# A change to a kernel

A Trainium2 kernel in raw Bass. Each change is traced through the code before it is run; then its result is given, and at the end why.

## The inputs

From the reference program:

~~~python
D_MODEL = 1024
BATCH = 1
SEQ = 256
DEPTH = 2
GRID_W = 64
NA_HEADS = 8
NA_HEAD_DIM = 64
NA_WIDTH = NA_HEADS * NA_HEAD_DIM
NA_WIN_ROWS = 8
NA_WIN_COLS = 16
NA_COL_BLOCK = NA_WIN_COLS
NA_KEY_COL_BLOCK = 2 * NA_WIN_COLS
DIFF_HEADS = 4
DIFF_HEAD_DIM = 64
DIFF_QK_WIDTH = DIFF_HEADS * 2 * DIFF_HEAD_DIM
DIFF_V_WIDTH = DIFF_HEADS * 2 * DIFF_HEAD_DIM
MLA_HEADS = 8
MLA_NOPE_DIM = 64
MLA_ROPE_DIM = 32
MLA_V_DIM = 64
MLA_Q_RANK = 384
MLA_KV_RANK = 256
MLA_WIDTH = MLA_HEADS * MLA_V_DIM
N_BRANCH = 3
BRANCH_WIDTH = 512
D_IN = 3 * NA_WIDTH + 2 * DIFF_QK_WIDTH + DIFF_V_WIDTH + MLA_Q_RANK + MLA_KV_RANK + MLA_ROPE_DIM + N_BRANCH * D_MODEL
D_FF = -(-8 * D_MODEL // (3 * 256)) * 256
ROPE_THETA = 500000.0
DIFF_ROT_DIM = DIFF_HEAD_DIM // 4
Q_BLOCK = 128
DN_ALPHA = (2 * DEPTH) ** 0.25
DN_BETA = (8 * DEPTH) ** -0.25
LN_EPS = 1e-5
RMS_EPS = 1e-6
CHUNK = 128
N_HEADS = 8
N_KV_HEADS = 2
HEAD_DIM = 64
GQA_GROUP = N_HEADS // N_KV_HEADS
SG_HEADS = 8
CONV_W = 3
def setup_inputs(seed=0):
    out = dict(first_inputs(seed))
    for name, value in second_inputs(seed + 1).items():
        if name != "x":
            out[name + "_2"] = value
    return out
def setup_inputs(seed=0):
    import zlib
    import numpy as np
    out = dict(_drawn_inputs(seed))
    spreads = {}
    factors = {'b_gate': 8.0,
     'na_rpb': 8.0,
     'diff_subln_g': 8.0,
     'mla_q_norm_g': 8.0,
     'mla_kv_norm_g': 8.0,
     'w_mla_qb': 3.157,
     'k_norm_g_2': 2.686,
     'sg_norm_g_2': 3.865,
     'conv_b_2': 3.826}
    for name, (base, spread) in spreads.items():
        noise = np.random.default_rng([zlib.crc32(name.encode()), seed]).standard_normal(out[name].shape)
        drawn = base * np.exp(spread * noise) if base else spread * noise
        out[name] = __import__('jax').numpy.asarray(drawn.astype(out[name].dtype))
    for name, factor in factors.items():
        out[name] = (out[name] * factor).astype(out[name].dtype)
    return out
~~~

## The kernel

This version passes the check below. Parts that the changes do not touch are left out, as marked.

~~~python
from contextlib import ExitStack
from collections import defaultdict, namedtuple
from itertools import chain
import math
import concourse.bass as bass
from concourse import mybir
F32 = mybir.dt.float32
F32R = mybir.dt.float32r
BF16 = mybir.dt.bfloat16
ALU = mybir.AluOpType
ACT = mybir.ActivationFunctionType
AX = mybir.AxisListType
P = 128
S = 256
# ... lines 15 to 17 left out
SPLIT = 4
# ... lines 19 to 21 left out
NSTEP = FF // FC
# ... lines 23 to 31 left out
SBUF = (
    ("raw", [P, RING, PIECE], F32), ("whi", [P, SPLIT, PIECE], F32R), ("wlo", [P, SPLIT, PIECE], F32R),
    ("x", [P, 2, D], F32), ("xT", [P, 8, 2, S], F32R),
    ("aTh", [P, 4, S], F32R), ("aTl", [P, 4, S], F32R), ("bTh", [P, 5, S], F32R), ("bTl", [P, 5, S], F32R),
    ("proj", [P, 2, PROJ], F32), ("gate", [P, 2, 2 * D], F32), ("vec", [P, 2 * D], F32),
    ("rpb", [P, 8, 2, S], F32), ("qk", [P, 2, 2 * S], F32), ("prob", [P, 4, 2, S], F32),
    ("probT", [P, 2, 2 * S], F32), ("ident", [P, P], F32),
    ("rope", [P, 2, 112], F32), ("half", [P, 16], F32), ("small", [P, 64], F32),
    ("bn", [P, 2, 2, 6], F32), ("mv", [P, 2, 2], F32), ("rs", [P, 8, 2], F32), ("ri", [P, 8, 2], F32),
    ("negm", [P, 4, 2, 2], F32), ("pcol", [P, 32], F32), ("lamc", [P, 2], F32),
)
SEMS = (
    "raw0", "raw1", "raw2",
    "w_hi", "w_lo", "w_used",
    "th0_sum",
    "free0", "free1", "free2",
    "x_in", "x_in2", "par", "vec", "lay", "gate_b", "gate_b2", "ln_in", "stored",
    "init",
    "dve_step", "act_step", "pool_step",
    "moments", "rstd",
    "normed",
    "x_sq", "x_root", "qk_sq", "qk_root", "vv_sq", "vv_root", "out_sq", "out_root",
    "turned", "turn_hi", "turn_lo",
    "gate_tanh", "merged",
    "rotated", "subln", "lam", "lam_exp",
# ... lines 57 to 64 stand in the diff
Kernel = namedtuple("Kernel", "nc t out m s raws free size first after call bank halves seen")
class Count(defaultdict):
    def __init__(self):
        super().__init__(int)
    def up(self, name, n=1):
        self[name] += n
        return self[name]
def ffn_names(b, L):
    seq = [((b, L, "up", c), (PIECE, PIECE)) for c in range(b)]
    for c in range(b, NSTEP):
        seq += [((b, L, "up", c), (PIECE, PIECE)), ((b, L, "dn", c - b), (PIECE,))]
    return seq + [((b, L, "dn", c), (PIECE,)) for c in range(NSTEP - b, NSTEP)]
def gemm_names():
    seq = []
    for L in range(DEPTH):
        seq += [((1, L, "n", j), (PIECE, PIECE)) for j in range(3)]
        seq += [((1, L, "d", j), (PIECE, PIECE)) for j in range(2)]
        seq += [((1, L, "lq"), (4 * MLA_Q,) * 2), ((1, L, "lkv"), (4 * (MLA_KV + MLA_R),) * 2)]
        seq += [((1, L, "d", 2), (PIECE, PIECE))]
        seq += [((1, L, "g", 0, j), (PIECE, PIECE)) for j in range(2)]
# ... lines 85 to 93 left out
    for L in range(DEPTH):
# ... lines 95 to 100 left out
def build(nc, t, out):
    first, after, call, size = {}, {}, {}, []
    for name, pieces in gemm_names():
        first[name], after[name], call[name] = len(size), len(size) + len(pieces), len(call) + 1
        size += pieces
    with ExitStack() as ctx:
        sb = [ctx.enter_context(nc.sbuf_tensor(name, shape, dt)) for name, shape, dt in SBUF]
        ps = ctx.enter_context(nc.psum_tensor("ps", [P, 8, 512], F32))
        named = dict(zip([n for n, _, _ in SBUF], sb))
        flat = named["rpb"][:].rearrange("p a b c -> p (a b c)")
        m = Tensors(*sb, ps, ps[:, 4:8, :].rearrange("p (t n) w -> p t (n w)", t=2),
                    flat[:, 0:NSTEP * 16].rearrange("p (c f k) -> p c f k", c=NSTEP, f=4),
                    flat[:, D:2 * D].rearrange("p (h q) -> p h q", h=8), flat[:, 2 * D:2 * D + 640], named["xT"][:, :, 0, :], named["xT"][:, :, 1, :])
        s = Sems(*[ctx.enter_context(nc.semaphore(name)) for name in SEMS])
        k = Kernel(nc, t, out, m, s, (s.raw0, s.raw1, s.raw2), (s.free0, s.free1, s.free2), size, first, after, call,
# ... lines 116 to 121 left out
def sync_program(k):
# ... lines 123 to 170 left out
    for L in range(DEPTH):
# ... lines 172 to 217 left out
    for L in range(DEPTH):
# ... lines 219 to 229 left out
        if L + 1 < DEPTH:
            SP.wait_ge(s.conv_up, 2 * NSTEP * L + 2)
# ... lines 232 to 236 left out
def pool_program(k):
    PO, t, m, s = k.nc.gpsimd, k.t, k.m, k.s
    n = Count()
    def rsqrt(sem, dst, hv, mul, eps, out=None):
        PO.wait_ge(sem, n.up(sem.name))
        PO.tensor_scalar(dst, dst, mul, eps, ALU.mult, ALU.add).then_inc(s.pool_step, 1)
        PO.wait_ge(s.pool_step, n.up("step"))
        PO.tensor_tensor(dst, dst, hv, ALU.pow).then_inc(out or s.rstd, 1)
    def rsqrt_moment(th):
        PO.wait_ge(s.moments, n.up("moments"))
        dst = m.small[:, th:th + 1]
        PO.tensor_scalar(dst, m.mv[:, th, 1:2], 1.0, LN_EPS, ALU.mult, ALU.add).then_inc(s.pool_step, 1)
# ... lines 249 to 257 left out
    def rope_tables(L):
# ... lines 259 to 261 left out
        else:
            PO.dma_start(m.cw, t["conv"][0]).then_inc(s.conv_w, 16)
# ... lines 264 to 271 left out
        o.then_inc(s.tables, 1)
    load_bias(0)
    for L in range(DEPTH):
# ... lines 275 to 293 left out
    for L in range(DEPTH):
# ... lines 295 to 305 left out
        if L + 1 < DEPTH:
            PO.wait_ge(s.conv_sum, 2 * NSTEP * (L + 1))
            PO.dma_start(m.cw, t["conv"][L + 1]).then_inc(s.conv_w, 16)
def tensor_program(k):
    PE, m, s = k.nc.tensor, k.m, k.s
    ps = m.ps
    n = Count()
    def gemm(name, kts, outs, width, stat, first=True, last=True, toff=0, ths=(0, 1), parts=None, before=None):
        i0 = k.first[name]
# ... lines 315 to 319 left out
        for th in ths:
            kt = 0
            for i, c in enumerate(kts):
                if parts is not None and i not in parts:
                    kt += c
                    continue
                hi, lo = views[i]
                if th == 0:
                    PE.wait_ge(s.w_lo, i0 + i + 1)
                for j in range(c):
                    if before:
                        before(th, kt)
                    ah = stat[0][:, toff + kt, th * P:(th + 1) * P]
                    al = stat[1][:, toff + kt, th * P:(th + 1) * P]
                    for b, o in enumerate(outs(th)):
                        PE.matmul(o, ah, hi[:, j, b], start=first and kt == 0, stop=False)
                    for b, o in enumerate(outs(th)):
                        PE.matmul(o, ah, lo[:, j, b], start=False, stop=False)
                    for b, o in enumerate(outs(th)):
                        mm = PE.matmul(o, al, hi[:, j, b], start=False, stop=last and j == c - 1 and i == len(kts) - 1)
                    kt += 1
                    if th == 0 and i == len(kts) - 1 and j == c - 1:
                        mm.then_inc(s.th0_sum, 1)
# ... lines 343 to 349 stand in the diff
                slot, j, end = (i0 + kt // 4) % SPLIT, kt % 4, kt == 7
                before(pair, kt)
                if pair == 0 and j == 0:
                    PE.wait_ge(s.w_lo, i0 + kt // 4 + 1)
# ... lines 354 to 369 stand in the diff
                    mm.then_inc(s.w_used, 1)
                    n.up("pieces")
    def wide(banks, width):
        return lambda th: [ps[:, banks[th], 0:width]]
    def narrow(th):
        return [ps[:, 4 + 2 * th + b, :] for b in range(2)]
    xT, aT, bT = (m.xTh, m.xTl), (m.aTh, m.aTl), (m.bTh, m.bTl)
    def x_cols(kt, th):
        return m.x[:, th, kt * P:(kt + 1) * P]
    def gate_cols(kt, th):
        return m.gate[:, th, kt * P:(kt + 1) * P]
    def turn_quarter(src, th, n4):
        bank = ps[:, 4 + 2 * th + n4, :].rearrange("p (k s) -> p k s", k=4)
        for kt in range(4):
            mm = PE.transpose(bank[:, kt, :], src(4 * n4 + kt, th), m.ident[:])
        mm.then_inc(s.turned, 1)
        return n.up("turn_lo")
    def turn_x(th, n4, ready=None):
        if ready:
            bank, nth = k.bank[ready, th]
# ... lines 390 to 394 left out
        if kt in (0, 4):
# ... lines 396 to 404 left out
    def half(name, th, kts, width, stat, toff=0, before=None):
        i0, b = k.first[name], next_bank(name, th)
        o, kt = ps[:, b, 0:width], 0
        for i, count in enumerate(kts):
            hi, lo = [x[:, (i0 + i) % SPLIT, 0:count * width].rearrange("p (k w) -> p k w", k=count)
# ... lines 410 to 412 left out
            for j in range(count):
                if before:
                    before(th, kt)
                ah, al = [x[:, toff + kt, th * P:(th + 1) * P] for x in stat]
                end = j == count - 1 and i == len(kts) - 1
                PE.matmul(o, ah, hi[:, j, :], start=kt == 0, stop=False)
                PE.matmul(o, ah, lo[:, j, :], start=False, stop=False)
                mm = PE.matmul(o, al, hi[:, j, :], start=False, stop=end)
                kt += 1
                if th == 0 and end:
# ... lines 423 to 426 left out
                if end:
                    k.halves.append((name, th))
                yield width
    def chunk(name, kts, width, stat, toff=0, before=None):
        return chain(*[half(name, th, kts, width, stat, toff, before) for th in range(2)])
# ... lines 432 to 465 left out
    def turn_probs(p0, i, buf):
# ... lines 467 to 470 left out
        for kt in range(2):
            for th in range(2):
                mm = PE.transpose(b[:, kt, th * P:(th + 1) * P], m.prob[:, buf, th, kt * P:(kt + 1) * P], m.ident[:])
# ... lines 474 to 478 left out
        for kt in range(2):
# ... lines 480 to 506 left out
    for L in range(DEPTH):
        def cols(*name):
            return chunk((1, L, *name), (4, 4), 512, xT)
        def branch(i, j, stat, before=None):
            return chunk((1, L, "b", i, j), (4,), 512, stat, before=before)
# ... lines 512 to 520 left out
        for i, (j, th, before) in enumerate(((0, 0, x_ready), (1, 0, x_ready_turn), (0, 1, x_ready), (1, 1, None))):
            for width in half((1, L, "n", j), th, (4, 4), 512, xT, before=before):
# ... lines 523 to 526 left out
        steps = chain(cols("n", 2), cols("d", 0), cols("d", 1), chunk((1, L, "lq"), (4, 4), MLA_Q, xT),
                      chunk((1, L, "lkv"), (4, 4), MLA_KV + MLA_R, xT), cols("d", 2))
# ... lines 529 to 570 left out
        def pairs_ready(m0):
            def ready(th, kt):
                if th == 0:
                    PE.wait_ge(s.pair_out, m0 + kt + 1)
            return ready
        steps = [cols("g", 0, 1)]
        steps += [chunk((1, L, "q", j), (3,), 384, bT, before=latent_ready) for j in range(2)]
        steps += [chunk((1, L, "kv", j), (2,), 512, bT, toff=3, before=latent_ready) for j in range(2)]
# ... lines 579 to 658 left out
        ready = pairs_ready(m0)
        def half_done(th, kt):
            ready(th, kt)
            if (th, kt) == (1, 0):
                mark((1, L, "w", "first"))
# ... lines 664 to 692 left out
        for i, (j, th, before) in enumerate(((0, 0, merged_ready), (1, 0, None), (0, 1, merged_ready), (1, 1, w_turn))):
            for width in half((1, L, "w", j), th, (4, 4), 512, xT, before=before):
                pass
            mark((1, L, "w", 3 + i))
        def h_turn(ths=(0, 1)):
            b = ps[:, 2, :].rearrange("p (k s) -> p k s", k=2)
            PE.wait_ge(s.hidden, n.up("hidden"))
# ... lines 700 to 702 left out
            mm.then_inc(s.h_turned, 1)
        end = NSTEP - 1
        def up(c, ths=(0, 1), parts=None, before=None):
            gemm((1, L, "up", c), (4, 4), wide((0, 1), 2 * FC), 2 * FC, xT, ths=ths, parts=parts, before=before)
        def down(c, ths=(0, 1), before=None):
            gemm((1, L, "dn", c), (2,), narrow, 512, aT, first=c == 0, last=c == NSTEP - 1, toff=c % 2 * 2,
                 ths=ths, before=before)
        def up_turn(th, kt):
            if kt == 0:
                bank_free(th)
            if (th, kt) == (0, 7):
                turn_x(1, 0)
            if (th, kt) == (1, 0):
                turn_x(1, 1)
            x_ready(th, kt)
        def h_ready():
            PE.wait_ge(s.h_lo, n.up("h_lo"))
        def last_turn(th, kt):
            if kt == 2:
                h_turn((0,))
        up(0, before=up_turn)
        PE.wait_ge(s.hidden, n.up("hidden"))
        up(1, (0,))
        bank_free(2)
        h_turn()
        up(1, (1,))
# ... lines 729 to 745 stand in the diff
        up(end, (1,), (0,), before=last_turn)
        h_ready()
        down(end, (0,))
        up(end, (1,), (1,))
        def last_half_turn(th, kt):
            if kt == 1:
                h_turn((1,))
        def first_x_turn(th, kt):
            if kt == 1:
                turn_x(0, 0)
        down(end - 1, (1,), last_half_turn)
        h_ready()
        down(end, (1,), first_x_turn)
        turn_x(0, 1)
    for L in range(DEPTH):
        def x_ready_turn(th, kt):
            x_ready(th, kt)
            if kt in ((1, 2), (5, 6))[L == 0]:
                turn_x(1, kt - (1, 5)[L == 0])
        for i, (name, kts, width, th, before) in enumerate((("q", (4, 4), 512, 0, x_ready), ("k", (8,), 256, 0, x_ready_turn),
                                                            ("q", (4, 4), 512, 1, x_ready), ("k", (8,), 256, 1, None))):
            for kt, _ in enumerate(half((2, L, name), th, kts, width, xT, before=before)):
# ... lines 768 to 777 left out
        for i, _ in enumerate(chunk((2, L, "vv"), (4, 4), 512, xT)):
# ... lines 779 to 785 left out
        def sg_mix(gh):
            b = next_bank((2, L, "m", gh), 0)
            PE.wait_ge(s.sg_in, L + 1)
# ... lines 789 to 791 left out
            mm.then_inc(s.sg_mixed, 1)
# ... lines 793 to 809 left out
        fill = filler((2, L, "at"), chain(chunk((2, L, "u"), (4, 4), 512, xT), sg_mix(0), sg_mix(1), sg_turn(0), sg_turn(1),
                                          *[chunk((2, L, "s", j), (4,), 512, bT, before=sg_ready) for j in range(2)]), 1000)
        def turn_outputs(kts, b):
# ... lines 813 to 816 left out
            mm.then_inc(s.o_turned, 1)
        def turn_weights(i):
# ... lines 819 to 821 left out
            for kt in range(2):
                for th in range(2):
                    mm = PE.transpose(ps[:, 5, kt * S + th * P:kt * S + (th + 1) * P],
                                      m.prob[:, i % 4, th, kt * P:(kt + 1) * P], m.ident[:])
            mm.then_inc(s.probs_turned, 1)
        fill(0, 0)
        for g in range(5):
# ... lines 829 to 833 left out
            if g < 4:
                PE.wait_ge(s.qk_out, g0 + g + 1)
                PE.wait_ge(s.exped, h0 + 2 * g)
                for th in range(2):
                    for j in range(2):
                        rows = slice(64 * j, 64 * j + 64)
# ... lines 840 to 868 left out
        def outputs_ready(th, kt):
            if th == 0 and kt < 2:
                PE.wait_ge(s.o_lo, 2 * L + kt + 1)
# ... lines 872 to 874 left out
        for i, (j, th, before) in enumerate(((0, 0, outputs_ready), (1, 0, None), (0, 1, out_turn), (1, 1, None))):
            for _ in half((2, L, "a", j), th, (4,), 512, aT, before=before):
                pass
            mark((2, L, "a", i))
        def conv_turn():
            PE.wait_ge(s.conv_up, 2 * NSTEP * L + 2)
            turned = ps[:, 4:6, :].rearrange("p b (f s) -> p (b f) s", f=2)
            for f in range(4):
                for th in range(2):
                    mm = PE.transpose(turned[:, f, th * P:(th + 1) * P],
                                      m.proj[:, 0, th * 512 + f * P:th * 512 + (f + 1) * P], m.ident[:])
            mm.then_inc(s.h_turned, 1)
            n.up("h_turned")
        def root_turn():
            PE.wait_ge(s.x_root, 4 * L + 4)
            for th in range(2):
                mm = PE.transpose(ps[:, 6, th * P:(th + 1) * P], m.small[:, 28 + th:29 + th].broadcast_to([P, P]), m.ident[:])
            mm.then_inc(s.h_turned, 1)
            n.up("h_turned")
        def up(c, before=None):
            gemm((2, L, "up", c), (4, 4), wide((0, 1), 2 * FC), 2 * FC, xT, before=before)
        def up_features(c):
            def ready(pair, kt):
                if kt == 0 and c == 1 and pair:
                    PE.wait_ge(s.conv_up, 2 * NSTEP * L + 2)
# ... lines 900 to 909 stand in the diff
            gemm((2, L, "dn", c), (2,), narrow, 512, aT, first=c == 0, last=c == NSTEP - 1, toff=c % 2 * 2, ths=(th,),
                 before=before)
        def up_turn(th, kt):
            if kt == 0:
                bank_free(th)
            if (th, kt) in ((0, 2), (0, 4)):
                n4 = kt // 2 - 1
                turn_x(1, n4, (2, L, "a", n4))
            x_ready(th, kt)
        def down_turn(th, kt):
            if kt == 1:
                for n4 in range(2):
                    turn_x(0, n4)
        up(0, before=up_turn)
        up_features(1)
        for c in range(2, NSTEP):
            up_features(c)
            for th in range(2):
                down(c - 2, th)
        for c in (NSTEP - 2, NSTEP - 1):
            down(c, 0)
            down(c, 1, down_turn if c == NSTEP - 1 and L + 1 < DEPTH else None)
def scalar_program(k):
    AC, t, m, s = k.nc.scalar, k.t, k.m, k.s
    ps = m.ps
    n = Count()
    def split_to(pieces):
        while n["split"] < min(pieces, len(k.size)):
# ... lines 938 to 942 left out
            AC.activation(m.whi[:, i % SPLIT, 0:w], m.raw[:, slot, 0:w], ACT.Copy).then_inc(s.w_hi, 1)
    def split(times=1):
        split_to(n["split"] + times)
    def turn_hi_quarter(th, n4, scale=1.0):
        AC.wait_ge(s.turned, n.up("turned"))
        AC.activation(m.xTh[:, 4 * n4:4 * n4 + 4, th * P:(th + 1) * P],
                      ps[:, 4 + 2 * th + n4, :].rearrange("p (k s) -> p k s", k=4), ACT.Copy,
# ... lines 950 to 953 left out
    def turn_hi_gains(th, n4, col):
        AC.wait_ge(s.turned, n.up("turned"))
        for kt in range(4):
            a = AC.activation(m.xTh[:, 4 * n4 + kt, th * P:(th + 1) * P], ps[:, 4 + 2 * th + n4, kt * P:(kt + 1) * P], ACT.Copy,
                              scale=m.pcol[:, col + 4 * n4 + kt:col + 4 * n4 + kt + 1])
        a.then_inc(s.turn_hi, 1)
    def wait_sum(name, th):
        if th:
            AC.wait_ge(s.w_used, k.after[name])
        else:
            AC.wait_ge(s.th0_sum, k.call[name])
    def evict(name, th):
        L, kind = name[1:3]
# ... lines 967 to 969 left out
        if kind in ("q", "k") and name[0] == 2:
            wait_sum(name, th)
            AC.wait_ge(s.x_root, 4 * L + th + 1)
            if kind == "q":
                dst, src = [v.rearrange("p (j g d) -> p j g d", j=2, g=4) for v in (m.gate[:, th, 0:512], o)]
                AC.activation(m.proj[:, th, 0:512].rearrange("p (g j d) -> p j g d", j=2, g=4), src, ACT.Copy, scale=root)
            else:
                dst, src = m.gate[:, th, 512:640], o[:, 0:P]
                AC.activation(m.proj[:, th, 512:768], o[:, 0:256], ACT.Copy, scale=root)
            AC.activation(dst, src, ACT.Square, scale=root).then_inc(free, 1)
            return
        if kind == "vv":
# ... lines 982 to 985 left out
            AC.activation(m.gate[:, th, 640:1152], v, ACT.Square).then_inc(s.vv_squared, 1)
# ... lines 987 to 992 left out
        if kind == "t":
            AC.wait_ge(s.turned, n.up("turned"))
            for i in range(2):
                kt = 2 * name[3] + i
                AC.activation(m.bTh[:, kt, :], o[:, i * S:(i + 1) * S], ACT.Copy,
                              scale=m.pcol[:, 4 + kt:5 + kt]).then_inc(s.turn_hi, 1)
        if kind in ("n", "d"):
# ... lines 1000 to 1002 left out
            AC.activation(m.proj[:, th, c0:c0 + 512], o, ACT.Copy, scale=scale).then_inc(free, 1)
        if kind in ("lq", "lkv"):
# ... lines 1005 to 1009 left out
            AC.activation(m.proj[:, th, c0:c0 + width], o[:, 0:width], ACT.Copy).then_inc(free, 1)
# ... lines 1011 to 1014 left out
        if kind == "q":
            wait_sum(name, th)
            AC.activation(m.proj[:, th, name[3] * 384:name[3] * 384 + 384], o[:, 0:384], ACT.Copy).then_inc(free, 1)
        if kind == "kv":
            c0 = 768 + name[3] * 384
            wait_sum(name, th)
            AC.activation(m.proj[:, th, c0:c0 + 384].rearrange("p (h e) -> p h e", e=96)[:, :, 0:64],
                          o.rearrange("p (h e) -> p h e", e=P)[:, :, 0:64], ACT.Copy).then_inc(s.k_out, 1)
# ... lines 1023 to 1033 left out
    def exp_pair(h0, p_free, g, scale, biased=False):
        for h in (2 * g, 2 * g + 1):
# ... lines 1036 to 1038 left out
            for th in range(2):
                src = m.prob[:, h % 4, th, :] if biased else ps[:, 3 + h % 2, th * S:(th + 1) * S]
                e = AC.activation(m.prob[:, h % 4, th, :], src, ACT.Exp, bias=m.negm[:, h % 4, 1, th:th + 1], scale=scale,
                                  accum_out=m.rs[:, h, th:th + 1])
            e.then_inc(s.exped, 1)
    def probs_out(p0, i, m_free):
# ... lines 1045 to 1047 left out
        AC.activation(m.probT[:, i % 2, :], ps[:, 5, :], ACT.Copy).then_inc(s.probs_out, 1)
    def pair_hi(m0, g):
        AC.wait_ge(s.pairs_mixed, m0 + g + 1)
        AC.activation(m.aTh[:, g, :], ps[:, 7, (g % 2) * S:(g % 2 + 1) * S], ACT.Copy).then_inc(s.pair_hi, 1)
    def outputs_hi(kts, bank):
        AC.wait_ge(s.o_turned, n.up("o_turned"))
        for i, kt in enumerate(kts):
            a = AC.activation(m.aTh[:, kt, :], ps[:, bank, i * S:(i + 1) * S], ACT.Copy, scale=m.pcol[:, kt:kt + 1])
        a.then_inc(s.o_hi, 1)
    def blocks_hi(dst, nkt, bank0, koff=0, gain=None):
        for b in range((nkt + 1) // 2):
# ... lines 1059 to 1061 left out
            if gain is None:
                AC.activation(dst[:, koff + 2 * b:koff + 2 * b + len(kts), :], bank[:, 0:len(kts), :],
                              ACT.Copy).then_inc(s.turn_hi, 1)
            else:
                for kt in kts:
                    AC.activation(dst[:, koff + kt, :], bank[:, kt % 2, :], ACT.Copy, scale=gain(kt)).then_inc(s.turn_hi, 1)
# ... lines 1068 to 1078 left out
    for L in range(DEPTH):
# ... lines 1080 to 1113 left out
        for g in range(5):
# ... lines 1115 to 1122 left out
            if g:
                AC.wait_ge(s.heads_mixed, n.up("diff"))
                for th in range(2):
# ... lines 1126 to 1128 left out
                    y = AC.activation(m.proj[:, th, C + 1024 + P * (g - 1):C + 1024 + P * g], o, ACT.Copy, scale=ri)
# ... lines 1130 to 1152 left out
        w0 = k.first[1, L, "w", 0]
        catch(1, L, "w", "first", ahead=0)
# ... lines 1155 to 1164 left out
        up0 = k.first[1, L, "up", 0]
# ... lines 1166 to 1170 left out
        def up_in(c):
            AC.wait_ge(s.w_used, k.after[1, L, "up", c])
            if n["h_turned"]:
                AC.wait_ge(s.h_turned, n["h_turned"])
            AC.activation(m.gate[:, :, 0:FC], ps[:, 0:2, 0:FC], ACT.Silu).then_inc(s.up_in, 1)
        def up_in_half(c, th):
            if th:
                AC.wait_ge(s.w_used, k.after[1, L, "up", c])
            else:
                AC.wait_ge(s.th0_sum, k.call[1, L, "up", c])
                if n["h_turned"]:
                    AC.wait_ge(s.h_turned, n["h_turned"])
            AC.activation(m.gate[:, th, 0:FC], ps[:, th, 0:FC], ACT.Silu).then_inc(s.up_in, 1)
        def h_hi(t=slice(0, S), b=0):
            AC.wait_ge(s.h_turned, n.up("h_turned"))
            AC.activation(m.aTh[:, b:b + 2, t], ps[:, 2, :].rearrange("p (k s) -> p k s", k=2)[:, :, t], ACT.Copy).then_inc(s.h_hi, 1)
        turn_hi(1)
        split_to(up0 + 4)
        up_in_half(0, 0)
        split()
# ... lines 1191 to 1202 stand in the diff
            AC.activation(m.aTh[:, c % 2 * 2:c % 2 * 2 + 2, :], m.prob[:, 1], ACT.Copy).then_inc(s.h_hi, 1)
        split()
        up_in(1)
        split()
# ... lines 1207 to 1216 stand in the diff
        later = k.after[1, L, "dn", NSTEP - 1]
        up_in_half(NSTEP - 1, 0)
        h_hi(slice(0, P))
        split_to(later + 1)
        up_in_half(NSTEP - 1, 1)
        split_to(later + 2)
        h_hi(slice(P, S))
        if L + 1 < DEPTH:
            turn_hi_quarter(0, 0)
            split_to(later + 3)
            turn_hi_quarter(0, 1)
            split_to(later + 4)
        else:
            AC.wait_ge(s.par, 80)
            turn_hi_gains(0, 0, 16)
            split_to(later + 3)
            turn_hi_gains(0, 1, 16)
    for L in range(DEPTH):
        if L:
            AC.wait_ge(s.normed, 8 * DEPTH + 4 * L + 2)
# ... lines 1237 to 1250 left out
        s0 = k.first[2, L, "s", 0]
        rounded = s0 + 1, s0 + 2, s0 + 2, s0 + 2, s0 + 3
        catch(2, L, "at", 0, 0, ahead=0)
        for g in range(5):
# ... lines 1255 to 1269 left out
            for j in range(2):
                i, head = 2 * g + j, 4 * j + g
                if g < 4:
# ... lines 1273 to 1275 left out
                    for th in range(2):
                        col = 32 + 8 * th + head
                        e = AC.activation(m.prob[:, i % 4, th, :], ps[:, 3 + j, th * S:(th + 1) * S], ACT.Exp,
# ... lines 1279 to 1292 left out
            catch(2, L, "a", i)
        for n4 in range(2):
            turn_hi_gains(0, n4, 24)
        for i in (2, 3):
            catch(2, L, "a", i)
        for n4 in range(2):
            turn_hi_gains(1, n4, 24)
        for th in range(2):
            for j in range(2):
                bank, nth = k.bank[(2, L, "a", j), th]
                AC.wait_ge(k.free[bank], nth)
            x_squares(th, 28)
        up4 = m.proj[:, 0, 0:1024].rearrange("p (t n) -> p t n", t=2)
        feats = m.proj[:, 0, 0:1024].rearrange("p (f s) -> p f s", f=4)
        conv = m.proj[:, 0, 1024:2048].rearrange("p (f s) -> p f s", f=4)
        act2 = m.proj[:, 0, 2048:2560].rearrange("p (f s) -> p f s", f=2)
        lows = m.proj[:, 1, 1024:2048].rearrange("p (f s) -> p f s", f=4)
        turned = ps[:, 4:6, :].rearrange("p b (f s) -> p (b f) s", f=2)
        def centre(c, src, pair):
            for f in (2 * pair, 2 * pair + 1):
# ... lines 1313 to 1324 stand in the diff
            AC.wait_ge(s.conv_sum, 2 * n.up("conv") - 1)
            AC.activation(act2, conv[:, 0:2, :], ACT.Silu).then_inc(s.conv_silu, 1)
        def hidden_hi(c):
            AC.wait_ge(s.conv_out, NSTEP * L + c + 1)
            AC.wait_ge(s.w_used, k.after[2, L, "dn", c - 2] if c > 1 else k.after[2, L, "a", 1])
            AC.activation(m.aTh[:, c % 2 * 2:c % 2 * 2 + 2, :], act2, ACT.Copy).then_inc(s.h_hi, 1)
        AC.wait_ge(s.x_root, 4 * L + 4)
        AC.wait_ge(s.conv_w, 16 * (L + 1))
        up = (2, L, "up", 0)
        for th in range(2):
            wait_sum(up, th)
            AC.activation(up4[:, th, :], ps[:, th, :], ACT.Copy, scale=m.small[:, 28 + th:29 + th]).then_inc(s.conv_up, 1)
            split_to(k.after[up] - 1 + th + SPLIT)
        AC.wait_ge(s.h_turned, n.up("h_turned"))
        for pair in range(2):
            centre(0, turned, pair)
        gate_silu()
        AC.wait_ge(s.h_turned, n.up("h_turned"))
# ... lines 1343 to 1357 stand in the diff
            centre(c, feats, 1)
            if c == NSTEP - 1:
                hidden_hi(c)
                split_to(k.after[up] + SPLIT)
            if c > 1:
                split_to(k.after[2, L, "dn", c - 2] + SPLIT)
        split_to(k.after[2, L, "dn", NSTEP - 2] + SPLIT)
        if L + 1 < DEPTH:
            AC.wait_ge(s.par, 32 + 48 * (L + 2))
            for n4 in range(2):
                turn_hi_gains(0, n4, 16)
def vector_program(k):
    DV, m, s = k.nc.vector, k.m, k.s
    ps = m.ps
    n = Count()
    def then(i):
        i.then_inc(s.dve_step, 1)
        DV.wait_ge(s.dve_step, n.up("step"))
    def split_to(pieces):
        while n["split"] < min(pieces, len(k.size)):
# ... lines 1378 to 1389 left out
    def apply(th, n4s=(0, 1)):
        if 0 in n4s:
            DV.wait_ge(s.rstd, n.up("rstd"))
        for n4 in n4s:
            c = slice(n4 * 512, n4 * 512 + 512)
            then(DV.scalar_tensor_tensor(out=m.x[:, th, c], in0=m.x[:, th, c], scalar=m.mv[:, th, 0:1], in1=m.vec[:, c],
                                         op0=ALU.subtract, op1=ALU.mult))
            DV.scalar_tensor_tensor(out=m.x[:, th, c], in0=m.x[:, th, c], scalar=m.small[:, th:th + 1],
                                    in1=m.vec[:, D + n4 * 512:D + n4 * 512 + 512], op0=ALU.mult,
                                    op1=ALU.add).then_inc(s.normed, 1)
    def turn_lo_quarter(th, n4, scale=1.0):
        h = m.xTh[:, 4 * n4:4 * n4 + 4, th * P:(th + 1) * P]
        DV.wait_ge(s.turn_hi, n.up("turn_hi"))
        DV.scalar_tensor_tensor(out=m.xTl[:, 4 * n4:4 * n4 + 4, th * P:(th + 1) * P],
# ... lines 1404 to 1408 left out
    def turn_lo_gains(th, n4, col):
        DV.wait_ge(s.turn_hi, n.up("turn_hi"))
        for kt in range(4 * n4, 4 * n4 + 4):
            o = slice(th * P, (th + 1) * P)
            a = DV.scalar_tensor_tensor(out=m.xTl[:, kt, o], in0=ps[:, 4 + 2 * th + n4, kt % 4 * P:(kt % 4 + 1) * P],
                                        scalar=m.pcol[:, col + kt:col + kt + 1], in1=m.xTh[:, kt, o].bitcast(F32), op0=ALU.mult,
                                        op1=ALU.subtract)
        a.then_inc(s.turn_lo, 1)
    def wait_sum(name, th):
        if th:
            DV.wait_ge(s.w_used, k.after[name])
        else:
            DV.wait_ge(s.th0_sum, k.call[name])
# ... lines 1422 to 1425 left out
    def evict(name, th):
        L, kind = name[1:3]
        bank, nth = k.bank[name, th]
        o, free = ps[:, bank, :], k.free[bank]
        if kind == "m":
            out_of_psum((2, L, "u"))
            DV.wait_ge(s.sg_mixed, n.up("sg_mixed"))
            for h in range(4 * name[3], 4 * name[3] + 4):
                a = DV.scalar_tensor_tensor(out=m.proj[:, :, VV2 + 64 * h:VV2 + 64 * h + 64],
                                            in0=o[:, h % 4 * P:(h % 4 + 1) * P].rearrange("p (t d) -> p t d", t=2),
                                            scalar=m.pcol[:, 8 + h:9 + h], in1=m.proj[:, :, U2 + 64 * h:U2 + 64 * h + 64],
                                            op0=ALU.add, op1=ALU.mult)
# ... lines 1438 to 1445 left out
        if kind in ("s", "a"):
# ... lines 1447 to 1452 left out
            DV.scalar_tensor_tensor(out=x, in0=o, scalar=m.small[:, col:col + 1], in1=x, op0=ALU.mult, op1=ALU.add).then_inc(free, 1)
# ... lines 1454 to 1457 left out
        if kind == "g":
# ... lines 1459 to 1465 left out
            DV.tensor_tensor(m.gate[:, th, c0:c0 + 512], o, m.vec[:, v0:v0 + 512], ALU.add).then_inc(free, 1)
# ... lines 1467 to 1471 left out
        if kind == "b":
# ... lines 1473 to 1476 left out
            DV.scalar_tensor_tensor(out=g, in0=g, scalar=1.0, in1=o, op0=ALU.add, op1=ALU.mult).then_inc(free, 1)
            if i:
                both = m.gate[:, th, j * 512:j * 512 + 512]
                DV.wait_ge(free, nth)
                add = DV.tensor_tensor(both, both, g, ALU.add)
                if i == 2:
                    add.then_inc(s.merged, 1)
        if kind == "w":
            x = m.x[:, th, name[3] * 512:name[3] * 512 + 512]
            wait_sum(name, th)
            DV.scalar_tensor_tensor(out=x, in0=x, scalar=ALPHA, in1=o, op0=ALU.mult, op1=ALU.add).then_inc(free, 1)
# ... lines 1488 to 1534 left out
    def biased_maxima(h0, p0, g):
        for h in (2 * g, 2 * g + 1):
# ... lines 1537 to 1539 left out
            for th in range(2):
                b = DV.tensor_tensor_reduce(m.prob[:, h % 4, th, :], ps[:, 3 + h % 2, th * S:(th + 1) * S], m.rpb[:, h, th, :], 1.0,
                                            -3e38, ALU.add, ALU.max, m.negm[:, h % 4, 0, th:th + 1])
            then(b)
            DV.tensor_scalar(m.negm[:, h % 4, 1, :], m.negm[:, h % 4, 0, :], -1.0, None, ALU.mult).then_inc(s.negm, 1)
    def normalise_pair(h0, g):
        DV.wait_ge(s.exped, h0 + 2 * g + 2)
        then(DV.reciprocal(m.ri[:, 2 * g:2 * g + 2, :], m.rs[:, 2 * g:2 * g + 2, :]))
        for h in (2 * g, 2 * g + 1):
            for th in range(2):
                p = m.prob[:, h % 4, th, :]
                a = DV.tensor_scalar(p, p, m.ri[:, h, th:th + 1], None, ALU.mult)
            a.then_inc(s.probs_in, 1)
    def subtract_pair(h0, g):
        DV.wait_ge(s.exped, h0 + 2 * g + 2)
        then(DV.reciprocal(m.ri[:, 2 * g:2 * g + 2, :], m.rs[:, 2 * g:2 * g + 2, :]))
        then(DV.scalar_tensor_tensor(out=m.ri[:, 2 * g + 1, :], in0=m.ri[:, 2 * g + 1, :], scalar=m.small[:, 8:9],
                                     in1=m.rs[:, 2 * g, :], op0=ALU.mult, op1=ALU.mult))
        p1, p2 = m.prob[:, 2 * g % 4], m.prob[:, (2 * g + 1) % 4]
        for th in range(2):
            a = DV.scalar_tensor_tensor(out=p1[:, th, :], in0=p2[:, th, :], scalar=m.ri[:, 2 * g + 1, th:th + 1], in1=p1[:, th, :],
                                        op0=ALU.mult, op1=ALU.add)
# ... lines 1562 to 1566 left out
    def blocks_lo(lo, hi, nkt, bank0, koff=0, gain=None):
        for b in range((nkt + 1) // 2):
            kts = range(2 * b, min(2 * b + 2, nkt))
            bank = ps[:, bank0 + b, :].rearrange("p (k s) -> p k s", k=2)
            if gain is None:
                sl = slice(koff + 2 * b, koff + 2 * b + len(kts))
                DV.wait_ge(s.turn_hi, n.up("turn_hi"))
                DV.tensor_tensor(lo[:, sl, :], bank[:, 0:len(kts), :], hi[:, sl, :].bitcast(F32),
                                 ALU.subtract).then_inc(s.turn_lo, 1)
            else:
                DV.wait_ge(s.turn_hi, n.up("turn_hi", len(kts)))
                for kt in kts:
                    DV.scalar_tensor_tensor(out=lo[:, koff + kt, :], in0=bank[:, kt % 2, :], scalar=gain(kt),
                                            in1=hi[:, koff + kt, :].bitcast(F32), op0=ALU.mult,
                                            op1=ALU.subtract).then_inc(s.turn_lo, 1)
    def rotate(x1, x2, c, sn, tmp1, tmp2):
# ... lines 1583 to 1587 left out
        return DV.tensor_tensor(x2, x2, tmp1, ALU.add)
    def outputs_lo(kts, bank):
        DV.wait_ge(s.o_hi, n.up("o_hi"))
        for i, kt in enumerate(kts):
            a = DV.scalar_tensor_tensor(out=m.aTl[:, kt, :], in0=ps[:, bank, i * S:(i + 1) * S], scalar=m.pcol[:, kt:kt + 1],
                                        in1=m.aTh[:, kt, :].bitcast(F32), op0=ALU.mult, op1=ALU.subtract)
        a.then_inc(s.o_lo, 1)
# ... lines 1595 to 1598 left out
    for L in range(DEPTH):
        n0 = k.first[1, L, "n", 0]
# ... lines 1601 to 1619 left out
        DV.tensor_reduce(m.small[:, 4:6], lp, AX.X, ALU.add).then_inc(s.lam, 1)
# ... lines 1621 to 1625 left out
        for g in range(5):
# ... lines 1627 to 1635 left out
            if g == 1:
                DV.wait_ge(s.lam_exp, L + 1)
                then(DV.scalar_tensor_tensor(out=m.small[:, 8:9], in0=m.small[:, 6:7], scalar=-1.0, in1=m.small[:, 7:8],
                                             op0=ALU.mult, op1=ALU.add))
# ... lines 1640 to 1699 left out
        w0 = k.first[1, L, "w", 0]
        catch(1, L, "w", "first", ahead=0)
# ... lines 1702 to 1713 left out
        up0 = k.first[1, L, "up", 0]
# ... lines 1715 to 1721 left out
        def add_down(th, name):
# ... lines 1723 to 1726 left out
            DV.scalar_tensor_tensor(out=m.x[:, th], in0=m.x[:, th], scalar=ALPHA, in1=m.down[:, th], op0=ALU.mult,
                                    op1=ALU.add).then_inc(s.x_sum, 1)
            DV.wait_ge(s.x_sum, n.up("x_sum"))
        hid = m.gate[:, :, 0:FC]
        def hidden():
            DV.wait_ge(s.up_in, n.up("up_in"))
            DV.tensor_tensor(hid, hid, ps[:, 0:2, FC:2 * FC], ALU.mult).then_inc(s.hidden, 1)
        def hidden_half(th):
            h = m.gate[:, th, 0:FC]
            DV.wait_ge(s.up_in, n.up("up_in"))
            DV.tensor_tensor(h, h, ps[:, th, FC:2 * FC], ALU.mult).then_inc(s.hidden, 1)
        def h_lo(t=slice(0, S), b=0):
            DV.wait_ge(s.h_hi, n.up("h_hi"))
            DV.tensor_tensor(m.aTl[:, b:b + 2, t], ps[:, 2, :].rearrange("p (k s) -> p k s", k=2)[:, :, t],
                             m.aTh[:, b:b + 2, t].bitcast(F32), ALU.subtract).then_inc(s.h_lo, 1)
        apply(1)
        turn_lo(1)
        split_to(up0 + 3)
        hidden_half(0)
        split_to(up0 + 4)
# ... lines 1747 to 1762 stand in the diff
            DV.tensor_tensor(m.aTl[:, hb, :], m.prob[:, 1], m.aTh[:, hb, :].bitcast(F32), ALU.subtract).then_inc(s.h_lo, 1)
        split()
        hidden()
        split()
# ... lines 1767 to 1776 stand in the diff
        later = k.after[1, L, "dn", NSTEP - 1]
        hidden_half(0)
        h_lo(slice(0, P))
        split_to(later + 1)
        add_down(0, (1, L, "dn", NSTEP - 1))
        hidden_half(1)
        for n4 in range(2):
            stats(0, n4)
        h_lo(slice(P, S))
        DV.wait_ge(s.vec, 32 * (L + 2))
        apply(0)
        if L + 1 < DEPTH:
            turn_lo_quarter(0, 0)
        else:
            DV.wait_ge(s.par, 80)
            turn_lo_gains(0, 0, 16)
        split_to(later + 2)
        add_down(1, (1, L, "dn", NSTEP - 1))
        if L + 1 < DEPTH:
            turn_lo_quarter(0, 1)
# ... lines 1797 to 1802 left out
    for L in range(DEPTH):
# ... lines 1804 to 1818 left out
        DV.tensor_reduce(root_k, sq[:, :, 8:10, :], AX.X, ALU.add).then_inc(s.qk_sq, 1)
        DV.tensor_reduce(root_q, sq[:, :, 0:8, :].rearrange("p t h d -> p t h d"), AX.X, ALU.add).then_inc(s.qk_sq, 1)
        DV.wait_ge(s.qk_sq, 2 * L + 2)
        DV.wait_ge(s.tables, L + 1)
        def rotate_rows(th, c0, heads, i):
# ... lines 1824 to 1830 left out
            return DV.tensor_tensor(x5[:, :, :, 1, :], x5[:, :, :, 1, :], w5[:, :, :, 0, :], ALU.add)
# ... lines 1832 to 1840 left out
        split_to(k.first[2, L, "u"] + 1)
# ... lines 1842 to 1859 left out
        s0 = k.first[2, L, "s", 0]
        rounded = s0 + 1, s0 + 2, s0 + 2, s0 + 2, s0 + 3
        split_to(s0)
        DV.wait_ge(s.vv_squared, 2 * L + 2)
        DV.tensor_reduce(root_v, sv, AX.X, ALU.add).then_inc(s.vv_sq, 1)
# ... lines 1865 to 1868 left out
        for g in range(5):
# ... lines 1870 to 1879 left out
            if g == 0:
# ... lines 1881 to 1887 left out
                a.then_inc(s.sg_in, 1)
# ... lines 1889 to 1905 left out
        catch(2, L, "a", 2, ahead=SPLIT - 1)
        catch(2, L, "a", 3)
        for n4 in range(2):
            turn_lo_gains(1, n4, 24)
        feats = m.proj[:, 0, 0:1024].rearrange("p (f s) -> p f s", f=4)
        conv = m.proj[:, 0, 1024:2048].rearrange("p (f s) -> p f s", f=4)
        act2 = m.proj[:, 0, 2048:2560].rearrange("p (f s) -> p f s", f=2)
        turned = ps[:, 4:6, :].rearrange("p b (f s) -> p (b f) s", f=2)
        lows = m.proj[:, 1, 1024:2048].rearrange("p (f s) -> p f s", f=4)
        roots = m.proj[:, 1, 0:S].unsqueeze(1).broadcast_to([P, 2, S])
        def taps(c, src, pair):
            DV.wait_ge(s.conv_in, n.up("conv_in"))
            for tap, to, of in ((0, slice(1, S), slice(0, S - 1)), (2, slice(0, S - 1), slice(1, S))):
                for f in (2 * pair, 2 * pair + 1):
                    a = DV.scalar_tensor_tensor(out=conv[:, f, to], in0=src[:, f, of], scalar=m.cw[:, c, f, tap:tap + 1],
                                                in1=conv[:, f, to], op0=ALU.mult, op1=ALU.add)
                if tap == 0:
                    then(a)
            a.then_inc(s.conv_sum, 1)
        def features_out(c, pair):
# ... lines 1926 to 1938 stand in the diff
            DV.tensor_tensor(act2, act2, conv[:, 2:4, :], ALU.mult).then_inc(s.conv_out, 1)
        def hidden_lo(c):
            hb = slice(c % 2 * 2, c % 2 * 2 + 2)
            DV.wait_ge(s.h_hi, n.up("h_hi"))
            DV.tensor_tensor(m.aTl[:, hb, :], act2, m.aTh[:, hb, :].bitcast(F32), ALU.subtract).then_inc(s.h_lo, 1)
        split_to(k.after[2, L, "up", 0] + SPLIT)
        for pair in range(2):
            taps(0, turned, pair)
        hidden()
        for c in range(1, NSTEP):
            up = (2, L, "up", c)
            features_out(c, 0)
            hidden_lo(c - 1)
            if c < NSTEP - 1:
                split_to(k.after[up] - 1 + SPLIT)
            taps(c, feats, 0)
            features_out(c, 1)
            split_to(k.after[up] - (c == NSTEP - 1) + SPLIT)
            if 1 < c < NSTEP - 1:
                split_to(k.after[2, L, "dn", c - 2] + SPLIT)
            taps(c, feats, 1)
            hidden()
        hidden_lo(NSTEP - 1)
        split_to(k.after[2, L, "up", NSTEP - 1] + SPLIT)
        for th in range(2):
# ... lines 1964 to 1967 left out
            for n4 in range(2):
                o = slice(n4 * 512, n4 * 512 + 512)
                DV.tensor_tensor(m.x[:, th, o], m.x[:, th, o], m.down[:, th, o], ALU.add).then_inc(s.normed, 1)
# ... lines 1971 to 2034 left out
~~~

## The check

Each version is built for the chip and then run in the instruction-level simulator with its race detector on. The run must end, and the outputs must be finite and agree with the reference within bounds. A version can fail by a data race, a semaphore race, a deadlock, NaN or inf, wrong values, a read of memory that it has not written, or a refusal by the build. The simulator fills memory that was never written with NaN and refuses most reads of bytes that still belong to an earlier tile.

## Change 1, to the kernel above

~~~diff
--- before.py
+++ after.py
@@ -57,8 +57,8 @@
     "qk_turned", "qk_out", "scored", "negm", "exped", "heads_out",
     "probs_in", "probs_turned", "probs_out", "heads_mixed", "pairs_mixed", "pair_hi", "pair_out",
     "latent_out", "k_out",
-    "up_in", "up_low", "up_read", "up_silu", "up_out", "hidden", "h_turned", "h_hi", "h_lo", "x_sum",
-    "tables", "vv_squared", "sg_in", "sg_mixed", "o_turned", "o_hi", "o_lo", "conv_w", "conv_up", "conv_in", "conv_sum", "conv_silu", "conv_out", "conv_low", "conv_read", "conv_root",
+    "up_in", "up_silu", "up_out", "hidden", "h_turned", "h_hi", "h_lo", "x_sum",
+    "tables", "vv_squared", "sg_in", "sg_mixed", "o_turned", "o_hi", "o_lo", "conv_w", "conv_up", "conv_in", "conv_sum", "conv_silu", "conv_out", "conv_root",
 )
 Sems = namedtuple("Sems", SEMS)
 Tensors = namedtuple("Tensors", [n for n, _, _ in SBUF] + ["ps", "down", "cw", "sgw", "brow", "xTh", "xTl"])
@@ -343,7 +343,7 @@
                     if th == 1 and j == c - 1:
                         mm.then_inc(s.w_used, 1)
                         n.up("pieces")
-    def by_features(name, before, first, joined=True):
+    def by_features(name, before, first):
         i0 = k.first[name]
         for pair in range(2):
             for kt in range(8):
@@ -354,16 +354,9 @@
                 for f in (2 * pair, 2 * pair + 1):
                     o, b = j * 2 * FC + f * P, f ^ first
                     hi, lo = [x[:, slot, o:o + P] for x in (m.whi, m.wlo)]
-                    if not joined:
-                        PE.matmul(ps[:, b, 0:S], hi, m.xTh[:, kt], start=kt == 0, stop=False)
-                        PE.matmul(ps[:, b, 0:S], lo, m.xTh[:, kt], start=False, stop=False)
-                        mm = PE.matmul(ps[:, b, 0:S], hi, m.xTl[:, kt], start=False, stop=end)
-                        continue
-                    if not end:
-                        PE.matmul(ps[:, b, :], hi, m.xT[:, kt], start=kt == 0, stop=False)
-                    mm = PE.matmul(ps[:, b, 0:S], lo, m.xTh[:, kt], start=False, stop=False)
-                    if end:
-                        mm = PE.matmul(ps[:, b, :], hi, m.xT[:, kt], start=False, stop=True)
+                    PE.matmul(ps[:, b, 0:S], hi, m.xTh[:, kt], start=kt == 0, stop=False)
+                    PE.matmul(ps[:, b, 0:S], lo, m.xTh[:, kt], start=False, stop=False)
+                    mm = PE.matmul(ps[:, b, 0:S], hi, m.xTl[:, kt], start=False, stop=end)
                 if pair == 0 and end:
                     mm.then_inc(s.th0_sum, 1)
                 if pair == 1 and j == 3:
@@ -729,17 +722,17 @@
         h_ready()
         down(0)
         h_turn()
-        reads = 2 * (end - 2) * L
+        reads = (end - 2) * L
         for c in range(2, end):
             def ready(pair, kt):
                 if kt == 0 and c > 2:
-                    PE.wait_ge(s.up_read, reads + 2 * (c - 3) + pair + 1)
+                    PE.wait_ge((s.up_silu, s.up_out)[pair], reads + c - 2)
                 elif kt == 0 and pair:
                     PE.wait_ge(s.h_lo, n["h_lo"] + 1)
             by_features((1, L, "up", c), ready, 0)
             h_ready()
             down(c - 1)
-        PE.wait_ge(s.up_read, reads + 2 * (end - 2))
+        PE.wait_ge(s.up_out, reads + end - 2)
         up(end, (0,))
         h_ready()
         down(end - 1, (0,))
@@ -900,10 +893,10 @@
                 elif kt == 0 and c == 1:
                     bank_free(2)
                 elif kt == 0:
-                    PE.wait_ge(s.conv_read, 2 * (NSTEP - 2) * L + 2 * (c - 2) + pair + 1)
+                    PE.wait_ge(s.conv_up, 2 * NSTEP * L + 2 * c + pair + 1)
                 if c == 1 and pair == 0 and kt in (4, 6):
                     (conv_turn, root_turn)[kt // 2 - 2]()
-            by_features((2, L, "up", c), ready, 2, joined=c < NSTEP - 1)
+            by_features((2, L, "up", c), ready, 2)
         def down(c, th, before=None):
             if not th:
                 PE.wait_ge(s.h_lo, n.up("h_lo"))
@@ -1191,12 +1184,11 @@
         up_in_half(0, 1)
         split()
         h_hi()
-        def low_out(c, pair):
-            wait_sum((1, L, "up", c), pair)
-            AC.activation(m.prob[:, 2 + pair], ps[:, 2 * pair:2 * pair + 2, S:2 * S], ACT.Copy).then_inc(s.up_low, 1)
-        def gate_silu():
-            AC.wait_ge(s.up_read, n.up("up_read", 2) - 1)
-            AC.activation(m.prob[:, 0], m.prob[:, 0], ACT.Silu).then_inc(s.up_silu, 1)
+        def gate_silu(c):
+            wait_sum((1, L, "up", c), 0)
+            if c > 2:
+                AC.wait_ge(s.up_out, n["up_out"])
+            AC.activation(m.prob[:, 0], ps[:, 0:2, 0:S], ACT.Silu).then_inc(s.up_silu, 1)
         def features_hi(c):
             AC.wait_ge(s.up_out, n.up("up_out"))
             AC.wait_ge(s.w_used, k.after[1, L, "dn", c - 2])
@@ -1207,10 +1199,8 @@
         h_hi(b=2)
         split()
         for c in range(2, NSTEP - 1):
-            low_out(c, 0)
-            gate_silu()
+            gate_silu(c)
             split()
-            low_out(c, 1)
             split()
             features_hi(c)
             split()
@@ -1313,12 +1303,6 @@
                 w = m.cw[:, c, f, :]
                 e = AC.activation(conv[:, f, :], src[:, f, :], ACT.Identity, bias=w[:, 3:4], scale=w[:, 1:2])
             e.then_inc(s.conv_in, 1)
-        def low_out(c, pair):
-            wait_sum((2, L, "up", c), pair)
-            if c > 1 or L:
-                AC.wait_ge(s.conv_read, 2 * (NSTEP - 2) * L + 2 * min(c - 1, NSTEP - 2) + pair - 1)
-            fs = slice(2 * pair, 2 * pair + 2)
-            AC.activation(lows[:, fs, :], ps[:, 2 - 2 * pair:4 - 2 * pair, S:2 * S], ACT.Copy).then_inc(s.conv_low, 1)
         def gate_silu():
             if n["conv"]:
                 AC.wait_ge(s.h_lo, DEPTH * (NSTEP + 1) + n["conv"])
@@ -1343,15 +1327,11 @@
         AC.activation(m.proj[:, 1, 0:S], ps[:, 6, 0:S], ACT.Copy).then_inc(s.conv_root, 1)
         for c in range(1, NSTEP):
             up = (2, L, "up", c)
-            if c < NSTEP - 1:
-                low_out(c, 0)
             hidden_hi(c - 1)
             if c < NSTEP - 1:
                 split_to(k.after[up] - 1 + SPLIT)
             AC.wait_ge(s.conv_up, 2 * NSTEP * L + 2 * c + 1)
             centre(c, feats, 0)
-            if c < NSTEP - 1:
-                low_out(c, 1)
             split_to(k.after[up] - (c == NSTEP - 1) + SPLIT)
             gate_silu()
             AC.wait_ge(s.conv_up, 2 * NSTEP * L + 2 * c + 2)
@@ -1747,16 +1727,12 @@
         hidden_half(1)
         split(2)
         h_lo()
-        def features_out(c, pair):
-            wait_sum((1, L, "up", c), pair)
-            DV.wait_ge(s.up_low, n.up("up_low"))
-            if pair and c > 2:
+        def features_gated(c):
+            wait_sum((1, L, "up", c), 1)
+            DV.wait_ge(s.up_silu, n.up("up_silu"))
+            if c > 2:
                 DV.wait_ge(s.h_lo, n["h_hi"])
-            DV.tensor_tensor(m.prob[:, pair], ps[:, 2 * pair:2 * pair + 2, 0:S], m.prob[:, 2 + pair], ALU.add).then_inc(s.up_read, 1)
-        def features_gated():
-            DV.wait_ge(s.up_silu, n.up("up_silu"))
-            DV.wait_ge(s.up_read, 2 * n["up_silu"])
-            DV.tensor_tensor(m.prob[:, 1], m.prob[:, 1], m.prob[:, 0], ALU.mult).then_inc(s.up_out, 1)
+            DV.tensor_tensor(m.prob[:, 1], ps[:, 2:4, 0:S], m.prob[:, 0], ALU.mult).then_inc(s.up_out, 1)
         def features_lo(c):
             hb = slice(c % 2 * 2, c % 2 * 2 + 2)
             DV.wait_ge(s.h_hi, n.up("h_hi"))
@@ -1767,10 +1743,8 @@
         h_lo(b=2)
         split()
         for c in range(2, NSTEP - 1):
-            features_out(c, 0)
             split()
-            features_out(c, 1)
-            features_gated()
+            features_gated(c)
             split()
             features_lo(c)
             split()
@@ -1926,13 +1900,7 @@
             wait_sum((2, L, "up", c), pair)
             fs = slice(2 * pair, 2 * pair + 2)
             DV.wait_ge(s.conv_root, L + 1)
-            if c == NSTEP - 1:
-                DV.tensor_tensor(feats[:, fs, :], ps[:, 2 - 2 * pair:4 - 2 * pair, 0:S], roots, ALU.mult).then_inc(s.conv_up, 1)
-                return
-            DV.wait_ge(s.conv_low, n.up("conv_low"))
-            DV.tensor_tensor(feats[:, fs, :], ps[:, 2 - 2 * pair:4 - 2 * pair, 0:S], lows[:, fs, :], ALU.add).then_inc(s.conv_read, 1)
-            DV.wait_ge(s.conv_read, n.up("conv_read"))
-            DV.tensor_tensor(feats[:, fs, :], feats[:, fs, :], roots, ALU.mult).then_inc(s.conv_up, 1)
+            DV.tensor_tensor(feats[:, fs, :], ps[:, 2 - 2 * pair:4 - 2 * pair, 0:S], roots, ALU.mult).then_inc(s.conv_up, 1)
         def hidden():
             DV.wait_ge(s.conv_silu, n.up("conv"))
             DV.wait_ge(s.conv_sum, 2 * n["conv"])
~~~

### Trace

1. Hunks in order.
- SEMS: drops up_low, up_read, conv_low, conv_read.
- by_features: loses the joined form. Each feature f now takes three 256-column matmuls into ps[:, b, 0:S], b = f ^ first.
- Tensor, block 1: reads = (end-2)*L; waits on up_silu (pair 0) or up_out (pair 1), and on up_out after the loop.
- Tensor, block 2: the conv_read wait becomes a conv_up wait; joined argument dropped.
- Scalar, block 1: low_out gone; gate_silu(c) reads ps banks 0 and 1 and writes prob[:, 0].
- Scalar, block 2: low_out and its conv_read wait and conv_low increments go.
- Vector, block 1: features_gated(c) reads ps banks 2 and 3 and prob[:, 0], writes prob[:, 1].
- Vector, block 2: features_out is one multiply by roots, incrementing conv_up.

2. Matmul arithmetic. The sum is hi·xTh + lo·xTh + hi·xTl. xTh and xTl are `named["xT"][:, :, 0, :]` and `[:, :, 1, :]`, so the old 512-column product held the same two terms in separate halves. The start flag falls on `kt == 0` of the hi·xTh matmul. Could one start clear another feature's bits? With first=0, f=0..3 uses banks 0..3; with first=2 it uses 2,3,0,1. Each group has its own bank, and the Trainium skill's PSUM page says the clear covers only the 2 KiB bank of the output. Closed.

3. Block 1, semaphore counts. ACT increments up_silu once per c in 2..end-1, and DVE increments up_out once, so end-2 each per layer. PE at c=3, pair 0 waits `up_silu >= reads + 1`, the silu of c=2 that reads banks 0 and 1. Pair 1 waits `up_out >= reads + 1`, the multiply of c=2 that reads banks 2 and 3. A middle trip, c=5, asks for 3, the count left by c=4. The last, c=end-1, asks for end-3. After the loop `up_out >= reads + end - 2` covers all; DVE waited for up_silu before that, so bank 0 and 1 reads are covered too. The counts are right.

4. Block 1, prob buffers. Does ACT overwrite prob[:, 0] while DVE still reads it? At c=3 gate_silu waits `up_out >= n["up_out"]`, which features_hi(2) raised, so the multiply is finished. Does DVE overwrite prob[:, 1] while ACT copies it? At c>2 it waits `h_lo >= n["h_hi"]`, and features_lo(c-1) waited for h_hi, so both readers are done. At c=2 the old attention readers of prob are PE transposes, earlier in PE order than the up gemm whose th0_sum ACT waits for; the Trainium skill's TensorE page gives in-order completion of matmuls. Closed.

5. Block 1, liveness. Pieces with lead 1: up0 0-1, up1 2-3, dn0 4, up2 5-6, dn1 7, up3 8-9. At c=2 gate_silu needs only pair 0. The following ACT splits need slots released by pair 1 of up2, which waits for the h_lo of step 1, not for anything of c=2. DVE's first split now precedes its multiply and needs only that ACT split. features_hi(2) needs up_out and dn0. Then dn1 frees the next slot. Three splits per trip match two up pieces and one down piece. No cycle found here.

6. Block 2, who increments conv_up. ACT does it for c=0, twice: `ACT.Copy, scale=m.small[...]).then_inc(s.conv_up, 1)` for th 0 and 1. DVE does it in features_out for each c from 1 to NSTEP-1, twice. That totals 2*NSTEP per layer, which matches the base `2 * NSTEP * L`. Thus in layer L, features_out(c, pair) brings conv_up to base + 2c + pair + 1. ACT confirms the numbering: `AC.wait_ge(s.conv_up, 2 * NSTEP * L + 2 * c + 1)` stands before `centre(c, feats, 0)`.

7. Block 2, what PE now asks for. The new line is `PE.wait_ge(s.conv_up, 2 * NSTEP * L + 2 * c + pair + 1)` at kt == 0, for c >= 2. What should be waited on is the reading of the previous step's bank. The old form was `2 * (c - 2) + pair + 1` on conv_read, whose count starts at c=1: at c=2 it asked for 1, the read of c=1, pair 0. The conv_up value for that read is 2*1 + 0 + 1 = 3. The new line at L=0, c=2, pair=0 asks for 5.

8. Can conv_up reach 5 before PE passes? After c=0 it is 2; after features_out(1, 0) and (1, 1) it is 3 and 4. The fifth increment is in features_out(2, 0), which begins with `wait_sum((2, L, "up", c), pair)`, i.e. th0_sum >= k.call of up 2. That th0_sum increment hangs on the pair 0, kt 7 matmul of by_features(up 2). `before(pair, kt)` runs at kt=0 ahead of those matmuls on PE's own queue, so PE waits for the eviction of a sum that it has not started. Could another program supply the missing count? ACT increments conv_up only in its c=0 loop, and the next layer's come after this loop. Nothing else printed raises it, and the total per layer is already accounted for. The cycle is PE -> conv_up 5 -> DVE -> th0_sum of up 2 -> PE.

9. Remaining block 2 places. features_out(c, 1) writes feats pair 1 after ACT's centre reads of the previous step; taps waits conv_in for those reads, and DVE's own taps(c-1) precede through conv_sum waits in hidden. The unused lows view is harmless. The roots operand is guarded by `DV.wait_ge(s.conv_root, L + 1)`. Reading one PSUM tensor and one SBUF tensor is legal for VectorE.

10. Weighing. Block 1's changes close on the counts and on h_lo/up_out. In block 2 the wait is one step too high and is met on every schedule at L=0, c=2, pair 0. The forecast is a hang in the first convolution feed-forward, with conv_up stopped at 4 while the tensor queue waits for 5.

Verdict before the run: it deadlocks (chance of passing: 3 in 100).

### Result

The version deadlocked.

~~~text
DeadlockException: Deadlock detected!
simulate(): machine quiescent with 8 timeline(s) still parked — deadlock:
  Core 0: PE waits for ACT, ACT waits for PE.
  Core 0: PE is stuck at I-6380 (EventSemaphore, just before kernel.py:357): conv_up (Sem174) is 4 and must be >= 5. ACT I-12184 (Activation, kernel.py:1320) would add 1, but comes 265 instructions after I-11804, where ACT is stuck; 39 more instructions would add to it.
  Core 0: ACT is stuck at I-11804 (Activation, kernel.py:936): w_used (Sem105) is 165 and must be >= 166. PE I-6454 (Matmult, kernel.py:359) would add 1, but comes 72 instructions after I-6380, where PE is stuck; 72 more instructions would add to it.
  Core 0: PL is stuck at I-10330 (DMACopy, kernel.py:308): conv_sum (Sem176) is 4 and must be >= 22. DVE I-14142 (TensorScalarPtr, kernel.py:1894) would add 1, but comes 7 instructions after I-14131, where DVE is stuck; 39 more instructions would add to it.
  Core 0: DVE is stuck at I-14131 (EventSemaphore, just before kernel.py:1903): th0_sum (Sem106) is 106 and must be >= 107. PE I-6429 (Matmult, kernel.py:359) would add 1, but comes 48 instructions after I-6380, where PE is stuck; 49 more instructions would add to it.
  Core 0: SP is stuck at I-9997 (DMACopy, kernel.py:140): w_lo (Sem104) is 169 and must be >= 170. DVE I-14136 (TensorTensor, kernel.py:1361) would add 1, but comes 3 instructions after I-14131, where DVE is stuck; 68 more instructions would add to it.
~~~

## Trying a fix

Steps 7 and 8 found it: at L=0, c=2, pair 0, PE needs conv_up 5 but it stays 4, while DVE needs th0_sum 107 from PE. ACT's w_used 166 also lies behind PE. The new wait must name step c-1's read, two lower.

~~~diff
--- before.py
+++ after.py
@@ -894,5 +894,5 @@
                     bank_free(2)
                 elif kt == 0:
-                    PE.wait_ge(s.conv_up, 2 * NSTEP * L + 2 * c + pair + 1)
+                    PE.wait_ge(s.conv_up, 2 * NSTEP * L + 2 * c + pair - 1)
                 if c == 1 and pair == 0 and kt in (4, 6):
                     (conv_turn, root_turn)[kt // 2 - 2]()
~~~

At c=2 PE now asks for 3 and 4, raised by features_out(1, 0) and (1, 1), which read banks 2, 3 and 0, 1: the banks each pair reuses. DVE raises them before it needs up 2. ACT's two c=0 increments come before conv_root, on which DVE waits, so the mixed count stays ordered. The remaining risk is a hidden race over feats or conv from the removed conv_read waits; the conv_up, conv_in and conv_sum waits appear to cover it. Chance of passing: 90 in 100.

The patched version passed the check.

The run confirms that waiting for the previous step's read ends the deadlock, and that no second fault appears in this check; the patched version was not run on a chip. The patch cures the fault. The awaited multiply is itself the read of the reused banks, so it adds no extra order and gives up no part of the change. No other printed wait needs mending. No run tested block 1's hunks alone, so they are not separately proven.

## Why change 1 failed

The deciding rule comes from the code: a wait must not need an increment that depends on instructions queued behind it. Before the change, `conv_read` started at c = 1, so `2 * (c - 2) + pair + 1` named the previous step's read of the pair's banks. A chip would hang too, because the Trainium skill's page on debugging hangs names unsatisfiable semaphore waits as a cause. The chip case is not run.

The trace in hindsight. The forecast was right, and steps 6 to 8 decided it. Step 4 leans on left-out attention lines for the first use of `prob`, and step 5 on left-out parts of the split code. The patched version keeps both changed paths of block 1, so its result settles those doubts for this check only.

To carry over. When a wait is moved to another semaphore, compute the awaited value and find the increment that reaches it. Confirm that this increment comes no earlier than the event the wait must cover, and that it does not depend on instructions behind the wait.
